# A change to a kernel

A Trainium2 kernel in Tile. Each change is traced through the code before it is run; then its result is given, and at the end why.

## The inputs

From the reference program:

~~~python
D_MODEL = 1024
BATCH = 1
SEQ = 1024
DEPTH = 1
DEC_BATCH = 1
DEC_SEQ = 32
PAST_LEN = 2048
CHUNK = 64
A_HEADS = 16
A_KV_HEADS = 2
A_HEAD_DIM = 64
A_GROUP = A_HEADS // A_KV_HEADS
WINDOW = 128
WIN_CHUNKS = WINDOW // CHUNK
A_Q_W = A_HEADS * A_HEAD_DIM
A_KV_W = A_KV_HEADS * A_HEAD_DIM
NUM_BUCKETS = 32
MAX_DISTANCE = 128
B_HEADS = 8
B_KEY_DIM = 128
B_VAL_DIM = D_MODEL // B_HEADS
B_KEY_W = B_HEADS * B_KEY_DIM
B_VAL_W = B_HEADS * B_VAL_DIM
D_FF = 2816
CONV_W = 3
PLE_DIM = 256
EPS = 1e-6
NEG_INF = -1e30
_SPLIT_SIZES = (A_Q_W, A_KV_W, A_KV_W, B_KEY_W, B_KEY_W, B_VAL_W, B_VAL_W, D_MODEL, D_MODEL)
IN_COLS = sum(_SPLIT_SIZES)
SPLIT_POINTS = tuple(int(s) for s in np.cumsum(_SPLIT_SIZES)[:-1])
kernel_name = "hybrid_swa_hgrn2_convffn_stream_step"
_drawn_inputs = setup_inputs
def setup_inputs(seed: int = 0) -> dict:
    key = jax.random.key(seed)
    ks = jax.random.split(key, 32)
    f32 = jnp.float32
    def nrm(k, shape, scale):
        return jax.random.normal(k, shape, f32) * scale
    def gain(k, shape):
        return 1.0 + 0.05 * jax.random.normal(k, shape, f32)
    w_cache = min(WINDOW, PAST_LEN)
    return {
        "x_prompt": nrm(ks[0], (BATCH, SEQ, D_MODEL), 1.0),
        "x_sample": nrm(ks[1], (DEC_BATCH, DEC_SEQ, D_MODEL), 1.0),
        "cache_win_k": nrm(ks[2], (DEPTH, DEC_BATCH, w_cache, A_KV_HEADS, A_HEAD_DIM), 1.0),
        "cache_win_v": nrm(ks[3], (DEPTH, DEC_BATCH, w_cache, A_KV_HEADS, A_HEAD_DIM), 1.0),
        "state_hgrn": nrm(ks[4], (DEPTH, DEC_BATCH, B_HEADS, B_KEY_DIM, B_VAL_DIM), 0.5),
        "cache_ffn_conv": nrm(ks[5], (DEPTH, DEC_BATCH, CONV_W - 1, D_FF), 1.0),
        "p_prompt": nrm(ks[6], (DEPTH, BATCH, SEQ, PLE_DIM), 1.0),
        "p_sample": nrm(ks[7], (DEPTH, DEC_BATCH, DEC_SEQ, PLE_DIM), 1.0),
        "rel_bias_table": nrm(ks[8], (NUM_BUCKETS, A_HEADS), 0.5),
        "lb_logits": nrm(ks[9], (DEPTH + 1, B_KEY_W), 0.5),
        "g_pre_mix": gain(ks[10], (DEPTH, D_MODEL)),
        "w_in": nrm(ks[11], (DEPTH, D_MODEL, IN_COLS), D_MODEL ** -0.5),
        "attn_sinks": nrm(ks[12], (DEPTH, A_HEADS), 0.5),
        "g_hgrn_out": gain(ks[13], (DEPTH, B_VAL_DIM)),
        "w_br_a": nrm(ks[14], (DEPTH, A_Q_W, D_MODEL), A_Q_W ** -0.5),
        "w_br_b": nrm(ks[15], (DEPTH, B_VAL_W, D_MODEL), B_VAL_W ** -0.5),
        "w_out": nrm(ks[16], (DEPTH, D_MODEL, D_MODEL), D_MODEL ** -0.5),
        "g_post_mix": gain(ks[17], (DEPTH, D_MODEL)),
        "g_pre_ffn": gain(ks[18], (DEPTH, D_MODEL)),
        "w_up": nrm(ks[19], (DEPTH, D_MODEL, 2 * D_FF), D_MODEL ** -0.5),
        "w_conv": nrm(ks[20], (DEPTH, CONV_W, D_FF), CONV_W ** -0.5),
        "b_conv": nrm(ks[21], (DEPTH, D_FF), 0.02),
        "w_down": nrm(ks[22], (DEPTH, D_FF, D_MODEL), D_FF ** -0.5),
        "g_post_ffn": gain(ks[23], (DEPTH, D_MODEL)),
        "w_ple": nrm(ks[24], (DEPTH, PLE_DIM, D_MODEL), PLE_DIM ** -0.5),
        "w_ple_gate": nrm(ks[25], (DEPTH, D_MODEL, D_MODEL), D_MODEL ** -0.5),
    }
def setup_inputs(seed=0):
    import zlib
    import numpy as np
    out = dict(_drawn_inputs(seed))
    spreads = {}
    factors = {'attn_sinks': 8.0, 'b_conv': 4.99}
    for name, (base, spread) in spreads.items():
        noise = np.random.default_rng([zlib.crc32(name.encode()), seed]).standard_normal(out[name].shape)
        drawn = base * np.exp(spread * noise) if base else spread * noise
        out[name] = __import__('jax').numpy.asarray(drawn.astype(out[name].dtype))
    for name, factor in factors.items():
        out[name] = (out[name] * factor).astype(out[name].dtype)
    return out
~~~

## The kernel

This version passes the check below. Parts that the changes do not touch are left out, as marked.

~~~python
from contextlib import ExitStack
import numpy as np
import concourse.bass as bass
import concourse.tile as tile
from concourse import mybir
from concourse.masks import make_identity
from concourse._compat import with_exitstack
F32 = mybir.dt.float32
F32R = mybir.dt.float32r
I32 = mybir.dt.int32
AF = mybir.ActivationFunctionType
ALU = mybir.AluOpType
# ... lines 13 to 20 left out
T = 1056
# ... lines 22 to 24 left out
H = 264
# ... lines 26 to 51 left out
):
    nc = tc.nc
    PSUM = bass.MemoryType.PSUM
    cp = ctx.enter_context(tc.tile_pool(name="cp", bufs=1, side="left"))
    wp = ctx.enter_context(tc.tile_pool(name="wp", bufs=1, side="left"))
# ... lines 57 to 63 left out
    def right(name, bufs=1):
        return tc.tile_pool(name=name, bufs=bufs, side="right", reuse_waits="tile")
    dma, gdma = nc.sync.dma_start, nc.gpsimd.dma_start
    V, S, G, E = nc.vector, nc.scalar, nc.gpsimd, nc.tensor
# ... lines 68 to 75 left out
    ones = cp.tile([P, 1], F32, name="ones")
    V.memset(ones[:], 1.0)
# ... lines 78 to 137 left out
        raws.append(raw or wp.tile([P, kt, n], F32, tag="wr", name=nm("wr"), bufs=2))
# ... lines 139 to 167 left out
    def rsqrt(pool, out, v, n, bufs=2):
# ... lines 169 to 248 left out
    with right("ap") as ap:
# ... lines 250 to 424 left out
        def h_sums(k):
            hs = [aq.tile([P, 384], F32, tag=f"hs{a}", name=nm("hs")) for a in range(4)]
            b11, b12, b21, b22 = (t[:] for t in hs)
# ... lines 428 to 431 left out
            V.tensor_tensor(b11, b11, b12, op=ALU.subtract)
            V.tensor_tensor(b12, b12, b22, op=ALU.subtract)
            V.tensor_tensor(b22, b22, b11, op=ALU.add)
            V.tensor_tensor(b21, b21, b22, op=ALU.subtract)
            for j, b in enumerate((b22, b12, b11, b21)):
# ... lines 437 to 443 left out
        with tc.tile_pool(name="np", bufs=1, side="right", reuse_waits="tile") as np_:
# ... lines 445 to 591 left out
            S.activation(first[:], ones[:], AF.Sqrt)
# ... lines 593 to 718 left out
        for i in range(8):
# ... lines 720 to 738 left out
            for j in range(9):
                at = lo_ + (hi_ - lo_) * j // 9
                small.setdefault(at, []).append(lambda i=i, j=j: scores(i, j))
                small.setdefault(at + 3, []).append(lambda i=i, j=j: turn(i, j))
                if j % 2 or j == 8:
                    js = (8,) if j == 8 else (j - 1, j)
                    small.setdefault(at + 5, []).append(lambda i=i, js=js: values(i, js))
# ... lines 746 to 827 left out
    with right("bp") as bp:
        def bt(tag, cols, bufs, dt=F32):
# ... lines 830 to 998 left out
                d["S"] = bp.tile([P, P], F32, tag="S", name=nm("S"), bufs=3)
# ... lines 1000 to 1018 left out
            new = bp.tile([P, P], F32, tag="S", name=nm("S"), bufs=3)
# ... lines 1020 to 1068 left out
        def at(m, f, *a):
            small.setdefault(m, []).append(lambda: f(*a))
# ... lines 1071 to 1073 left out
        for j, m in ((1, 0), (2, 2), (3, 3)):
            at(m, t_split_late, j)
        for h in range(8):
# ... lines 1077 to 1079 left out
            at(m0 + 11, decay, h)
            for g in range(3):
                at(m0 + 12 + 3 * g, factors, h, g)
            at(m0 + (14 if h else 16), k_turn, h, 0)
            at(m0 + (17 if h else 19), k_turn, h, 1)
            at(m1, v_turn, h, 0)
            at(m1 + 3, v_turn, h, 1)
            at(m1 + 6, k_turn, h, 2)
            at(m1 + 8, v_turn, h, 2)
            last = h == 7
            for j in range(9):
                t_in = m1 + 2 + (j if last else j * 3 // 2)
                at(t_in, tile_in, h, j)
                at(t_in + (1 if last else 2), tile_out, h, j)
            for g, m in enumerate((12, 13, 15) if last else (16, 18, 21)):
                at(m1 + m, group_out, h, g)
# ... lines 1096 to 1104 left out
        at(len(pieces) - 3, back)
        at(len(pieces) - 2, more)
# ... lines 1107 to 1142 left out
        lq = ctx.enter_context(
            tc.tile_pool(name="lq", bufs=1, side="left", reuse_waits="tile"))
# ... lines 1145 to 1201 left out
    def norm_sums(pool, sq, tiles, scale):
# ... lines 1203 to 1206 left out
        for i, (c, m_) in enumerate(tiles):
            E.matmul(t[:m_, i:i + 1], sq[:, c:c + m_], ones[:], start=True, stop=True)
# ... lines 1209 to 1212 left out
        return rs
    z = [page(lq, g, [P, 8, H], "z") for g in range(4)]
    ops = [[None] * 7, [None] * 7]
    where = (("l4", "l6", "l7", "r0", "r1", "r2", "l5"), ("r3", "r5", "r6", "r7", "l0", "l1", "r4"))
    octx = ExitStack()
    foctx = ExitStack()
    fo = foctx.enter_context(right("fo"))
    rbT = fo.tile([P, T], F32, name="rbT")
    oz = octx.enter_context(right("oz"))
    sqz = [fo.tile([P, H], F32, tag=f"sqz{g}", name=nm("sqz")) for g in range(4)]
    x1q = [[None, None] for _ in range(4)]
    def z_out(c, g, b):
        S.mul(z[g][:, c, :].bitcast(F32), b[:, :H], gph[:, c:c + 1])
        if c == 0:
            S.activation(sqz[g][:], b[:, :H], AF.Square)
        else:
            sq = oz.tile([P, H], F32, tag="sq", name=nm("sq"), bufs=2)
            S.activation(sq[:], b[:, :H], AF.Square)
            V.tensor_tensor(sqz[g][:], sqz[g][:], sq[:], op=ALU.add)
    rss = {}
    def x_load(g):
        if g > 1:
            t = page(lq, g - 2, [P, 8, H], "x")[:].bitcast(F32)
            x1q[g] = [t[:, 0:4, :], t[:, 4:8, :]]
            for i in range(2):
                gdma(x1q[g][i], xt_d[:, 4 * i:4 * i + 4, H * g:H * g + H])
            return
        for i in range(2):
            x1q[g][i] = oz.tile([P, 4, H], F32, tag="x4", name=nm("x4"), bufs=3)
            gdma(x1q[g][i][:], xt_d[:, 4 * i:4 * i + 4, H * g:H * g + H])
    def sums88(t, g, sq):
        for i in range(3):
            o = t[:88, 3 * (g % 2) + i:3 * (g % 2) + i + 1]
            for k, q in enumerate(sq):
                E.matmul(o, q[:, 88 * i:88 * i + 88], ones[:], start=k == 0, stop=k == len(sq) - 1)
    def pair_norm(p, scale, t=None, late=False):
        sums = t is None
        t = t or tr_bank()
        v = fo.tile([P, 6], F32, tag="nv", name=nm("nv"), bufs=1)
        rs = fo.tile([P, 6], F32, tag="nr", name=nm("nr"), bufs=1)
        V.memset(v[:], 1.0)
        for g in (2 * p, 2 * p + 1) if sums else ():
            sums88(t, g, [sqz[g]])
        V.tensor_scalar(v[:88], t[:88, 0:6], scale, EPS, op0=ALU.mult, op1=ALU.add)
        rsqrt(fo, rs[:], v[:], 6, 1)
        def rows():
            for h in range(2):
                o = H * (2 * p + h)
                norm_rows(rs[:, 3 * h:3 * h + 3], T88, rbT[:, o:o + H])
        if sums and not late:
            rows()
        return rows
    def x1_sum(g, i):
        rb = rbT[:, H * g:H * g + H]
        zz = z[g][:, 4 * i:4 * i + 4, :].bitcast(F32)
        x = x1q[g][i]
        V.tensor_tensor(zz, zz, rb.unsqueeze(1).to_broadcast([P, 4, H]), op=ALU.mult)
        V.tensor_tensor(x[:], x[:], zz, op=ALU.add)
        gdma(x1_d[:, 4 * i:4 * i + 4, H * g:H * g + H], x[:])
    def x1_gain(g, i, ks=range(4)):
        for k in ks:
            S.mul(z[g][:, 4 * i + k, :].bitcast(F32), x1q[g][i][:, k, :], g_ffn[:, 4 * i + k:4 * i + k + 1])
    def x1_part(g):
        for i in range(2):
            x1_sum(g, i)
            x1_gain(g, i)
    def x1_squares(g):
        for i in range(2):
            x = x1q[g][i]
            S.activation(x[:], x[:], AF.Square)
            V.tensor_tensor(x[:, 0:2, :], x[:, 0:2, :], x[:, 2:4, :], op=ALU.add)
            if i == 0:
                sqz[g] = fo.tile([P, H], F32, tag=f"sqz{g}", name=nm("sq1"))
                V.tensor_tensor(sqz[g][:], x[:, 0, :], x[:, 1, :], op=ALU.add)
            else:
                V.tensor_tensor(x[:, 0, :], x[:, 0, :], x[:, 1, :], op=ALU.add)
                V.tensor_tensor(sqz[g][:], sqz[g][:], x[:, 0, :], op=ALU.add)
    def x1_square(g, i):
        x = x1q[g][i]
        S.activation(x, x, AF.Square)
# ... lines 1293 to 1298 stand in the diff
    def op_part(p, j, src):
        at = where[p][j]
        t = ops[p][j] = page(lq if at[0] == "l" else rp, at[1], [P, 2, 4, H], "op")
        S.copy(t[:, 0], src)
        V.tensor_tensor(t[:, 1], src, t[:, 0].bitcast(F32), op=ALU.subtract)
    def build_ops(p):
        def part(j, src):
            op_part(p, j, src)
        q0, q1 = z[2 * p], z[2 * p + 1]
        b11, b21 = q0[:, 0:4, :].bitcast(F32), q0[:, 4:8, :].bitcast(F32)
        b12, b22 = q1[:, 0:4, :].bitcast(F32), q1[:, 4:8, :].bitcast(F32)
        part(0, b11)
        V.tensor_tensor(b11, b11, b12, op=ALU.subtract)
        V.tensor_tensor(b12, b12, b22, op=ALU.subtract)
        yield
        part(6, b22)
        V.tensor_tensor(b22, b22, b11, op=ALU.add)
        part(1, b22)
        yield
        part(2, b21)
        V.tensor_tensor(b21, b21, b22, op=ALU.subtract)
        part(3, b12)
        yield
        part(4, b11)
        yield
        part(5, b21)
        yield
    ple_w, pT = [], {}
    def p_load(g):
        pool, tag = (oz, "pc") if g < 2 else (wp, "wr")
        xs = pool.tile([P, 2, 2, H], F32R, tag=tag, name=nm("pc"), bufs=2)
        dma(xs[:].bitcast(F32), pc_d[g][:])
        pT[g] = xs
    def ple_product(g, beside):
        xs = pT.pop(g)
        for c in range(8):
            if c % 4 == 0:
                t = oz.tile([P, 4, H], F32, tag="x4", name=nm("ple"), bufs=3)
            if c % 2 == 0:
                b = pf.tile([P, 2, 512], F32, tag="st", name=nm("st"), bufs=3)
            product(b[:, c % 2, :H], ple_w[c // 4], slice((c % 4) * P, (c % 4 + 1) * P),
                    [xs[:, 0, k, :] for k in range(2)], [xs[:, 1, k, :] for k in range(2)],
                    ((0, 0), (1, 1)))
            if c % 2:
                S.copy(t[:, c % 4 - 1:c % 4 + 1, :], b[:, :, :H])
            if c % 4 == 3:
                gdma(ple_d[:, c - 3:c + 1, H * g:H * g + H], t[:])
            for f in beside.pop(8 * g + c, ()):
                f()
    raw_w, ready_w = {}, []
    def unit_raw(u):
        pool, tag = (wp, "wr") if u % 2 == 0 else (fp, "wx")
        t = []
        for h in (0, DFF):
            t.append(pool.tile([P, KT, P], F32, tag=tag, name=nm("wu"), bufs=2))
            dma(t[-1][:], rows_cols(w_up, 0, h + u * P, P, KT)[0])
        raw_w[u] = t
    def unit_parts(u, s1, place, out):
        f1, f2 = raw_w.pop(u)
        a11, a12, a21, a22 = f1[:, 0:4, :], f1[:, 4:8, :], f2[:, 0:4, :], f2[:, 4:8, :]
        def parts(i, src):
            t = place(i)
            S.copy(t[:, 0], src)
            V.tensor_tensor(t[:, 1], src, t[:, 0].bitcast(F32), op=ALU.subtract)
            out(i, t)
        adder = V if u < 1 else G
        parts(0, a11)
        adder.tensor_tensor(s1, a21, a22, op=ALU.add)
        adder.tensor_tensor(a21, a11, a21, op=ALU.add)
        adder.tensor_tensor(a11, a11, s1, op=ALU.add)
        yield
        parts(1, a11)
        yield
        parts(2, a12)
        adder.tensor_tensor(a12, a12, a11, op=ALU.add)
        yield
        for i, src in enumerate((a21, s1, a22, a12)):
            parts(3 + i, src)
            yield
    def part_tile(i=0):
        return wp.tile([P, 2, 4, P], F32R, tag="wb", name=nm("wt"), bufs=8)
# ... lines 1380 to 1382 left out
        bufs = [page(lq, 6 + i, [P, 2, 2, 4, P], "pw") for i in range(2)]
# ... lines 1384 to 1421 left out
            if i == 3 and u + 1 < NF:
                unit_raw(u + 1)
            n_parts[0] += 1
    early = early_parts()
    for p in range(2):
        for c in range(8):
            if p and c == 5:
                load_ple()
            w = next_w(2)
            for g in (2 * p, 2 * p + 1):
                z_out(c, g, block(w, ALL, Ra[g], Rb[g], KS, H))
                if p == 0 and (c, g) != (0, 0):
                    next(early, None)
            if p == 0:
                if c == 6:
                    x_load(0)
                continue
            if c == 0:
                pair_norm(0, 0.25 / D)
                x1_part(0)
            if c == 1:
                x1_squares(0)
                x_load(1)
                x1_part(1)
                op0 = build_ops(0)
            if 2 <= c < 6:
                next(op0)
            if c == 4:
                x1_squares(1)
                p_load(0)
                p_load(1)
            if c == 6:
                for _ in op0:
                    pass
                x_load(2)
                x_load(3)
                p_load(2)
                p_load(3)
    qctx.close()
    qctx = ExitStack()
    pf = qctx.enter_context(tc.tile_pool(name="pf", bufs=1, space=PSUM, reuse_waits="tile"))
    for i in range(4):
        load_part(i)
    t = tr_bank()
    v = fo.tile([P, 12], F32, tag="nv", name="nv2", bufs=1)
    rs = fo.tile([P, 12], F32, tag="nr", name="nr2", bufs=1)
    V.memset(v[:], 1.0)
    for g in (0, 1):
        sums88(t[:, 6:12], g, [sqz[g]])
    for g in (2, 3):
        sums88(t, g, [sqz[g]])
    for a, sc in ((0, 0.25 / D), (6, 1.0 / D)):
        V.tensor_scalar(v[:88, a:a + 6], t[:88, a:a + 6], sc, EPS, op0=ALU.mult, op1=ALU.add)
    rsqrt(fo, rs[:], v[:], 12, 1)
    def rows(p):
        for h in range(2):
            o, a = H * (2 * p + h), 6 * (1 - p) + 3 * h
            norm_rows(rs[:, a:a + 3], T88, rbT[:, o:o + H])
    beside = {}
    def at(m, f, *a, on=()):
        def run():
            with behind(*on):
                f(*a)
        beside.setdefault(m, []).append(run)
    def minus(a, b):
        V.tensor_tensor(a, a, b, op=ALU.subtract)
    def q_rows(g, i):
        return z[g][:, 4 * i:4 * i + 4, :].bitcast(F32)
    b11, b21, b12, b22 = q_rows(2, 0), q_rows(2, 1), q_rows(3, 0), q_rows(3, 1)
    at(6, rows, 1, on=(E,))
    at(9, rows, 0, on=(E,))
    for n, (g, i) in enumerate(((2, 0), (2, 1), (3, 0), (3, 1))):
        at(7, x1_sum, g, i)
        for h in range(2):
            at((11, 13, 17, 19)[n] + h, x1_gain, g, i, (2 * h, 2 * h + 1), on=(S,))
    at(15, op_part, 1, 0, b11, on=(S,))
    at(16, op_part, 1, 2, b21, on=(S,))
    at(18, minus, b11, b12)
    at(21, op_part, 1, 6, b22, on=(S,))
    at(21, minus, b12, b22)
    at(21, lambda: V.tensor_tensor(b22, b22, b11, op=ALU.add))
    at(23, op_part, 1, 1, b22, on=(S,))
    at(23, minus, b21, b22)
    at(25, op_part, 1, 3, b12, on=(S,))
    for g in range(4):
        ple_product(g, beside)
    assert not beside
    octx.close()
    fctx = ExitStack()
    fp = fctx.enter_context(right("fp"))
    us0 = fp.tile([P, T + 2], F32, tag="a", name="us0", bufs=2)[:, 0:T]
    Sp = page(lq, 3, [P, 4, 2, H], "Sp")
    s1c, U2, nU3, t12 = (Sp[:, i].bitcast(F32) for i in range(4))
    rb4 = rbT[:].rearrange("p (a h c) -> p a h c", a=2, h=2)
    def ff_tail(f, ab, u):
        w0, w1, w2 = (cvec[:, j * NF + f:j * NF + f + 1] for j in range(3))
        bc = cvec[:, 3 * NF + f:3 * NF + f + 1]
        n = T + 2
        a = fp.tile([P, T + 2], F32, tag="a", name=nm("a"), bufs=2)
        V.tensor_copy(tails[:, 0, :, f], ab[:, 1024:1026])
        V.tensor_copy(tails[:, 1, :, f], ab[:, 1058:1060])
        with behind(V):
            V.tensor_copy(ab[:, 1026:1028], cach[:].rearrange("p (j f) -> p j f", j=2)[:, :, f])
        S.activation(a[:], ab[:, 0:n], AF.Identity, scale=w0, bias=bc)
        V.scalar_tensor_tensor(a[:], ab[:, 1:1 + n], w1, a[:], op0=ALU.mult, op1=ALU.add)
        V.scalar_tensor_tensor(a[:], ab[:, 2:2 + n], w2, a[:], op0=ALU.mult, op1=ALU.add)
        S.activation(a[:], a[:], AF.Gelu_apprx_tanh)
        V.tensor_tensor(u, u, rbT[:], op=ALU.mult)
        V.tensor_tensor(u[:, 0:1024], a[:, 0:1024], u[:, 0:1024], op=ALU.mult)
        V.tensor_tensor(u[:, 1024:T], a[:, 1026:1058], u[:, 1024:T], op=ALU.mult)
        dma(act_d[f][:], u)
    def last_ops(n):
        if n == 0:
            unit_raw(1)
        if n < 3:
            load_part(4 + n)
        with behind(S, V):
# ... lines 1539 to 1548 stand in the diff
        ab = fp.tile([P, 4 + T], F32, tag="ab", name=nm("ab"), bufs=2)
        G.memset(ab[:, 0:2], 0.0)
        us = us0 if u == 0 else Up[:, u % 2, :].bitcast(F32)
        us4 = us.rearrange("p (a h c) -> p a h c", a=2, h=2)
        w = {}
        def mults(i, t, first, ps):
            n = 7 * u + i
            if i not in w:
                w[i] = ready_w[n]
            for p in ps:
                for k in range(4):
                    wh, wl = w[i][:, 0, k, :], w[i][:, 1, k, :]
                    xh, xl = ops[p][i][:, 0, k, :], ops[p][i][:, 1, k, :]
                    o = t[:, p, 0:H]
                    E.matmul(o, wh, xh, start=first and k == 0, stop=False, skip_group_check=True)
                    E.matmul(o, wh, xl, start=False, stop=False, skip_group_check=True)
                    E.matmul(o, wl, xh, start=False, stop=k == 3, skip_group_check=True)
        def v(t, ps):
            return t[:, ps[0]:ps[-1] + 1, 0:H]
        def after(i, ps):
            x, y, zz = v(X, ps), v(Y, ps), v(Z, ps)
            sl = slice(ps[0], ps[-1] + 1)
            if i == 0:
                S.copy(s1c[:, sl], x)
            elif i == 1:
                V.tensor_tensor(U2[:, sl], s1c[:, sl], y, op=ALU.subtract)
            elif i == 2:
                V.tensor_tensor(ab[:, 2:2 + T].rearrange("p (a h c) -> p a h c", a=2, h=2)[:, sl, 0, :],
                                x, rb4[:, sl, 0, :], op=ALU.mult)
            elif i == 3:
                V.tensor_tensor(nU3[:, sl], y, s1c[:, sl], op=ALU.subtract)
            elif i == 4:
                V.tensor_tensor(us4[:, sl, 1, :], nU3[:, sl], zz, op=ALU.subtract)
            elif i == 5:
                V.tensor_tensor(us4[:, sl, 0, :], y, s1c[:, sl], op=ALU.subtract)
            elif i == 7:
                S.copy(t12[:, sl], zz)
            elif i == 8:
                V.tensor_tensor(nU3[:, sl], nU3[:, sl], t12[:, sl], op=ALU.add)
            else:
                V.tensor_tensor(t12[:, sl], U2[:, sl], zz, op=ALU.add)
        def done():
            V.tensor_tensor(ab[:, 2:2 + T].rearrange("p (a h c) -> p a h c", a=2, h=2)[:, :, 1, 0:232],
                            t12[:, :, 0:232], rb4[:, :, 1, 0:232], op=ALU.mult)
            for p, o in ((0, 2 + 496), (1, 2 + 1026)):
                V.tensor_tensor(ab[:, o:o + 32], t12[:, p, 232:H], rb4[:, p, 1, 232:H], op=ALU.mult)
            ff_tail(u, ab, us)
        order = ((0, X, True, (0,)), (1, Y, True, (1,)), (2, X, False, (2,)), (3, Y, False, (3,)),
                 (4, Z, True, (4,)), (5, Y, False, (5,)), (6, Z, False, (6,)))
        first_ = order[:2] + ((2, X, False, ()),) + order[3:6] + ((6, Z, False, (2, 6)),)
        early = ((0, X, True, (0,)), (6, Z, True, (7,)), (2, X, False, ()), (1, Y, True, (1,)),
                 (3, Y, False, (3, 8)), (4, Z, False, (4, 6)), (5, Y, False, (2, 5)))
        for ps, steps in (((0,), first_), ((1,), early)) if u == 0 else (((0, 1), order),):
            for n, (i, t, first, then) in enumerate(steps):
                if u:
                    prepare(7 * u + n + AHEAD)
                elif ps == (1,):
                    with behind(S, V):
                        prepare(n + AHEAD + 2)
                mults(i, t, first, ps)
                if ps == (1,) and n == 1:
                    with behind(E):
                        x1_t.append(pair_norm(1, 1.0 / D, late=True))
                if ps == (1,) and n == 4:
                    with behind(E):
                        x1_t[0]()
                for a in then:
                    with behind(*((V,) if ps == (0,) and a == 2 else ())):
                        after(a, ps)
                if u == 0 and ps == (0,):
                    last_ops(n)
        done()
    Up = None
    for u in range(NF):
        if u == 1:
            Up = page(lq, 2, [P, 2, T], "Up")
        if u == NF - 1:
            limit[0] = len(plan)
            load_raw()
            load_raw()
# ... lines 1629 to 1671 left out
    def x2_rows(g):
# ... lines 1673 to 1677 left out
        elif g == 1:
# ... lines 1679 to 1801 left out
~~~

## The check

Each version is built for the chip and then run in the instruction-level simulator with its race detector on. The run must end, and the outputs must be finite and agree with the reference within bounds. A version can fail by a data race, a semaphore race, a deadlock, NaN or inf, wrong values, a read of memory that it has not written, or a refusal by the build. The simulator fills memory that was never written with NaN and refuses most reads of bytes that still belong to an earlier tile. Tile gives a tile its slot at its first write; tiles of one tag take their slots in the order in which the code first writes them, while other ready work may be reordered; a deadlock over slots is found when the kernel is built.

## Change 1, to the kernel above

~~~diff
--- before.py
+++ after.py
@@ -1293,6 +1293,8 @@
     def x1_add(g):
         a, b = x1q[g]
         V.tensor_tensor(a, a, b, op=ALU.add)
+    def x1_fold(g):
+        a, b = x1q[g]
         V.tensor_tensor(a[:, 0:2, :], a[:, 0:2, :], a[:, 2:4, :], op=ALU.add)
         sqz[g] = fo.tile([P, H], F32, tag=f"sqz{g}", name=nm("sq1"))
         V.tensor_tensor(sqz[g][:], a[:, 0, :], a[:, 1, :], op=ALU.add)
@@ -1539,10 +1541,17 @@
             if n < 2:
                 for i in range(2):
                     x1_square(2 + n, i)
-            elif n < 4:
-                x1_add(n)
-            elif n < 6:
-                op_part(1, n, (b11, b21)[n - 4])
+            elif n == 2:
+                x1_add(2)
+            elif n == 3:
+                x1_fold(2)
+                x1_add(3)
+                S.activation(us0[:, 0:1], ones[:], AF.Gelu_apprx_tanh)
+            else:
+                if n == 4:
+                    x1_fold(3)
+                if n < 6:
+                    op_part(1, n, (b11, b21)[n - 4])
     x1_t = []
     def up_unit(u):
         X, Y, Z = (pf.tile([P, 2, 512], F32, tag="st", name=nm("st"), bufs=3) for _ in range(3))
~~~

### Trace

**Step 1. The hunks.**
- Hunk 1 cuts `x1_add(g)` in two. The first half keeps the add of `b` into `a`. The new `x1_fold(g)` takes the fold of `a[:, 0:2]` with `a[:, 2:4]`, the new `sqz[g]` tile (pool `fo`, tag `sqz{g}`) and its one write. SBUF only, all on VectorE.
- Hunk 2 spreads the calls in `last_ops(n)`: n=2 add(2); n=3 fold(2), add(3) and a one-column Gelu into `us0[:, 0:1]` (pool `fp`, tag `a`, 2 slots); n=4 fold(3), then `op_part(1, 4, b11)`; n=5 `op_part(1, 5, b21)`; n=6 nothing. No PSUM tile or shape changes.

**Step 2. Is any operation lost or doubled?** `last_ops` runs where `u == 0 and ps == (0,)`, with n from 0 to 6 over `first_`.
- n=0 and 1: `x1_square(2 + n, i)` for both halves, as before.
- n=2: formerly add and fold of group 2; now the add alone.
- n=3: fold(2), then add(3).
- n=4: fold(3), then `op_part` with `(b11, b21)[0]`.
- n=5: `n == 4` is false, `n < 6` is true, index 1, giving `b21`.
- n=6: both inner conditions are false.

Each group gets square, add, fold in that order, once. The printed body of `x1_add` is the complete old function, so nothing was hidden between its halves. The arithmetic is identical.

**Step 3. Does a page get overwritten between add and fold?** For g > 1 the squares live in `page(lq, g - 2, [P, 8, H], "x")`, so group 2 is on left page 0 and group 3 on left page 1. The second entry of `where` is `("r3","r5","r6","r7","l0","l1","r4")`. So `op_part(1, 4, ...)` claims l0 and `op_part(1, 5, ...)` claims l1.
- l0: its new tile is first written by `S.copy(t[:, 0], src)` at n=4. The last read of group 2 is in fold(2) at n=3, `V.tensor_tensor(sqz[g][:], a[:, 0, :], a[:, 1, :], op=ALU.add)`. That is earlier in program order.
- l1: its new tile is first written at n=5. The last read of group 3 is fold(3) at n=4, traced before `op_part(1, 4)` and hence before l1 is claimed.

At n=4 there is a whole trip to spare before l1 is claimed. The S copy on l0 crosses from a VectorE reader to a ScalarE writer, and the slot release depends on all accessors, so the wait is generated. The body of `page` is left out; its calls are traced in the same relative order as before, apart from the fold moving.

**Step 4. Is `sqz[2]` or `sqz[3]` ready for its reader, and is the old tile free?** The reader is `sums88(t, g, [sqz[g]])` inside `pair_norm(1, 1.0 / D, late=True)`, called at `ps == (1,) and n == 1`, a whole pass later. Python rebinds `sqz[3]` in fold(3) at pass 0, n=4, so the call picks up the new tile. The earlier tiles of those tags were last read by the `sums88` calls before `rsqrt(fo, rs[:], v[:], 12, 1)`, all traced before `up_unit(0)`. The single slot of each tag is therefore released by work that does not depend on the new write. No slot cycle arises.

**Step 5. Is the Gelu instruction legal?** Out is `us0[:, 0:1]`, fp32 SBUF, 128 partitions by 1. In is `ones[:]`, `[P, 1]` fp32, filled by `V.memset(ones[:], 1.0)` near the top, in pool `cp`, which is never rotated. The passing kernel holds the same shape with `S.activation(first[:], ones[:], AF.Sqrt)`, and `AF.Gelu_apprx_tanh` is used in `ff_tail`. Its purpose is to bring the Gelu table in early. The Trainium skill, on ScalarE's activation LUTs, says that a pass of the compiler back end puts a load before every activation that needs one, so a Sqrt in between (the body of `rsqrt` is left out) would cost time and not correctness.

**Step 6. Does the value 0.84 written by Gelu(1) survive in column 0 of `us0`?** `us4` splits T = 1056 as a=2, h=2, c=264, so column 0 is a=0, h=0, c=0. Its real writer is i=5: `V.tensor_tensor(us4[:, sl, 0, :], y, s1c[:, sl], op=ALU.subtract)` with `sl = slice(0, 1)`, columns 0 to 263. In `first_` that is n=5, traced after the activation at n=3. The overlap on column 0 is a write after write on the same tile, ScalarE then VectorE, and Tile tracks it, so VectorE waits. The i=4 write at n=4 covers columns 264 to 527 and is disjoint. Pass 1 writes columns 528 to 1055. All 1056 columns hold true values before `ff_tail` reads `u`.

**Step 7. Does the earlier first write of `us0` upset slot order or hang?** Tag `a` has two slots. `us0` takes one at its first write; the next tile of the tag is `a` in `ff_tail(0, ...)`, first written after `done()` starts. Formerly `us0` was first written at n=4 by VectorE, now at n=3 by ScalarE; either comes before `ff_tail`. Should the scheduler put the n=4 VectorE write ahead of the deferred activation, it is still the same tile and slot.

The region under `fp` was `oz`'s, and with `reuse_waits="tile"` the first write waits for those of its users whose tiles lie on its own bytes, among `x4` tiles with their `ple_d` stores, `pc` and `sq`. All of these were traced before `octx.close()` and depend on earlier ScalarE and PE work, never on this activation. ScalarE may stall a little at n=3. What follows on ScalarE (the l0 copy, weight parts from `prepare`) is not needed by those stores. No cycle is visible. The body of `behind` is left out; the block sits inside the same `with behind(S, V)` as before and names the same engines.

**Step 8. Neighbours on VectorE.** Fold(2) now stands directly before add(3), touching page 0 and page 1 separately, and fold(3) stands before the subtract of `op_part(1, 4)`. The in-place fold feeding the `sqz` add is a same-engine read after write, as in the old text, and the skill's VectorE page says a DRAIN alone does not make that safe. Tile adds the semaphores from its access history, and no critical section is involved. There is no pool growth: the tiles have the same count and sizes.

**Step 9. Weighing.** No fault was found. The riskiest new access is the Gelu write to `us0[:, 0:1]`; it is closed by the overlapping VectorE write at i=5, which comes later in program order on the same tile. Next is the fold after the add, closed by `op_part(1, 5)` claiming l1 only at n=5. The residual doubt lies in `behind` and `page`, which are not printed. The forecast is a pass.

Verdict before the run: it passes the check (chance of passing: 94 in 100).

### Result

The version passed the check.

## Why change 1 passed

A near version deadlocked:

~~~text
DeadlockException: Deadlock detected!
Tile Sp_2377_14907 (needed by I-14925, InstTensorCopy from kernel.py::1579) is waiting for a slot of tag 'pg3' of pool 'lq' (bufs=1); all of that tag's slots are held by z_2197_13365.
Tile wu_2440_15651 (needed by I-15652, InstDMACopy from kernel.py::1356) is waiting for a slot of tag 'wr' of pool 'wp' (bufs=2); all of that tag's slots are held by wu_2404_15152, wu_2405_15154.
Tile ab_2423_15421 (needed by I-15422, InstMemset from kernel.py::1557) is waiting for a slot of tag 'ab' of pool 'fp' (bufs=2); all of that tag's slots are held by ab_2381_14911, ab_2412_15206.
[cut]
~~~

From that version to this one:

~~~diff
--- before.py
+++ after.py
@@ -1505,4 +1505,5 @@
     at(23, op_part, 1, 1, b22, on=(S,))
     at(23, minus, b21, b22)
+    at(25, op_part, 1, 3, b12, on=(S,))
     for g in range(4):
         ple_product(g, beside)
@@ -1550,5 +1551,6 @@
                 if n == 4:
                     x1_fold(3)
-                op_part(1, n if n < 6 else 3, (b11, b21, b12)[n - 4])
+                if n < 6:
+                    op_part(1, n, (b11, b21)[n - 4])
     x1_t = []
     def up_unit(u):
~~~

The easiest break is over page slots. `Sp = page(lq, 3, ...)` takes tag `pg3`, which `z[3]` holds until its last reader has run. Sp's first write is `S.copy(s1c[:, sl], x)`, traced at n=0 of the first pass. `b12` and `b22` are halves of `z[3]`, so every use of them must not depend on that write. Here the last is `at(25, op_part, 1, 3, b12, on=(S,))`, run inside `ple_product` before `octx.close()`; `last_ops` then hands `op_part` only `b11` and `b21`, halves of `z[2]`, whose page 2 is claimed by `Up` at u=1.

The near version called `op_part(1, 3, b12)` at n=6, six trips after that copy. The message names Sp waiting for `pg3`, "held by z_2197_13365". The rule, which step 3 states: a slot frees only after all its tile's accessors. That the late reader was tied behind the waiting copy through `with behind(S, V)` is likely, as `behind` is not printed. The `wu` and `ab` waits are likely downstream.

The new folds keep l0 and l1 safe: fold(2) at n=3 precedes `op_part(1, 4, ...)`, fold(3) at n=4 precedes `op_part(1, 5, ...)`.

On a chip. No chip run of this version is shown, and a pass in the simulator leaves that open.

The trace in hindsight. The forecast was right. Step 3 decided it for the new lines: recounted, the folds at n=3 and n=4 end before `where[1][4]` (l0) and `where[1][5]` (l1) are claimed at n=4 and n=5. Step 6's columns also hold: 0 to 263, 264 to 527, then 528 to 1055. 

Page 3 was never tested: step 2 notes that `last_ops(6)` does nothing, yet not that a `z[3]` read there would block Sp. Step 5's "same shape" for `first` rests on a left-out line, and steps 3 and 7 lean on the unprinted `page` and `behind`. The pass settles those doubts for the build and the simulator only.

To carry over. When work is moved between trips around a page's reuse, list every reader of the old tile and check that none depends on, or is queued behind, the first write of the tile that takes over its slot.
